# A change to a kernel

A Trainium2 kernel in raw Bass. Each change is traced through the code before it is run; then its result is given, and at the end why.

## The inputs

From the reference program:

~~~python
D_MODEL = 1024
BATCH = 1
SEQ = 512
DEPTH = 1
SB_HEADS = 8
SB_HEAD_DIM = 64
SB_WIDTH = SB_HEADS * SB_HEAD_DIM
SB_BLOCK = 128
GLA_HEADS = 4
GLA_DK = 64
GLA_DV = 128
GLA_KW = GLA_HEADS * GLA_DK
GLA_VW = GLA_HEADS * GLA_DV
GLA_RANK = 16
GLA_TAU = 16.0
GLA_CHUNK = 64
D_FF = 2816
CONV_WIDTH = 3
EPS = 1e-6
IN_SIZES = (SB_WIDTH, SB_WIDTH, SB_WIDTH,
            GLA_KW, GLA_KW, GLA_VW, GLA_VW,
            GLA_RANK,
            D_MODEL, D_MODEL)
IN_TOTAL = sum(IN_SIZES)
DEPTH_2 = 2
N_MIXERS = 2
N_A_LAYERS = (DEPTH_2 + 1) // 2
N_B_LAYERS = DEPTH_2 // 2
CHUNK = 128
GATE_WIDTH = D_MODEL
GATE_GROUPS = 8
GATE_GROUP_DIM = GATE_WIDTH // GATE_GROUPS
WINDOW_DILATIONS = ((128, 1), (512, 4), (2048, 16))
N_DIL_GROUPS = len(WINDOW_DILATIONS)
ATT_HEADS = 8
HEAD_DIM = 64
ATT_WIDTH = ATT_HEADS * HEAD_DIM
N_BUCKETS = 32
MAX_EXACT = N_BUCKETS // 2
REL_MAX_DISTANCE = max(w for w, _ in WINDOW_DILATIONS)
D_FF_2 = 4 * D_MODEL
NEG_INF = -1e30
def setup_inputs(seed=0):
    out = dict(first_inputs(seed))
    for name, value in second_inputs(seed + 1).items():
        if name != "x":
            out[name + "_2"] = value
    return out
def setup_inputs(seed=0):
    import zlib
    import numpy as np
    out = dict(_drawn_inputs(seed))
    spreads = {}
    factors = {'b_gate': 8.0,
     'b_alpha': 2.968,
     'gla_norm_g': 6.777,
     'norm_ffn_g': 3.176,
     'conv_b': 8.0,
     'a_ln_g_2': 2.889,
     'a_ln_b_2': 7.053}
    for name, (base, spread) in spreads.items():
        noise = np.random.default_rng([zlib.crc32(name.encode()), seed]).standard_normal(out[name].shape)
        drawn = base * np.exp(spread * noise) if base else spread * noise
        out[name] = __import__('jax').numpy.asarray(drawn.astype(out[name].dtype))
    for name, factor in factors.items():
        out[name] = (out[name] * factor).astype(out[name].dtype)
    return out
~~~

## The kernel

This version passes the check below. Parts that the changes do not touch are left out, as marked.

~~~python
import math
from contextlib import ExitStack
import numpy as np
import concourse.bass as bass
from concourse import mybir
F32 = mybir.dt.float32
F32R = mybir.dt.float32r
ALU = mybir.AluOpType
ACT = mybir.ActivationFunctionType
AX = mybir.AxisListType.X
P = 128
T = 512
D = 1024
KD = D // P
# ... lines 15 to 19 left out
SLOTS = 4
LOOK = SLOTS - 1
UT = 8
# ... lines 23 to 25 left out
TAU = 16.0
NEG = -1e30
OFF_Q, OFF_K, OFF_V = 0, 512, 1024
# ... lines 29 to 37 stand in the diff
N_GLA, N_SB = len(GLA_UNITS), 24
SB_R, SB_G, SB_Q, SB_V, SB_PAIR = 3, 4, 6, 8, 6
STREAM = [("ga", 1), ("gla", N_GLA), ("sb", N_SB), ("branch", 8), ("wout", 8), ("ffin", 2 * KF), ("ffout", 3 * KD),
          ("cgv", 8), ("cgu", 8), ("cgout", 8),
          ("up00", 16), ("down00", 16), ("up01", 16), ("down01", 16),
          ("dil", 36), ("dilout", 4),
# ... lines 44 to 51 left out
for _name, _n in [("ga", 1), ("gla", N_GLA), ("sb", N_SB), ("branch", 16), ("wout", 8), ("ffin", 2 * KF), ("ffout", 8),
                  ("cgu", 8), ("cgout", 8), ("up00", 16), ("down00", 8), ("up01", 16), ("down01", 8),
                  ("dil", 36), ("dilout", 12), ("up10", 16), ("down10", 8), ("up11", 16), ("down11", 8)]:
    A0[_name] = NA
    NA += _n
X_SPLITS = ["wout", "ffout", "cgout", "down01", "dilout"]
SQUARES = ["start", "wout", "ffout", "cgout", "down01", "dilout", "down11"]
NORMS = [n for n in SQUARES if n != "ffout"]
X0 = {n: KD * (i + 1) for i, n in enumerate(X_SPLITS)}
S0 = {n: KD * (i + (i > SQUARES.index("ffout"))) for i, n in enumerate(SQUARES)}
N0 = {n: i for i, n in enumerate(NORMS)}
# ... lines 63 to 68 left out
G_MIX, G_FFN, G_FIN, G_MIX2, G_MLP2, G_FIN2, G_BG = 0, 1, 2, 3, 5, 7, 8
# ... lines 70 to 72 left out
C_LNG = C_GG + 4
C_LNB = C_LNG + KD
NP = C_LNB + KD
# ... lines 76 to 82 stand in the diff
CGU_BANKS = (6, 7)
SPATIAL_BEHIND = {3: (0,), 4: (1, 2), 5: (3, 4), 6: (5, 6), 7: (7,)}
CO = {0: 0, 1: 512, 3: 896, 2: 1024}
# ... lines 86 to 132 left out
        self.eng, self.sem, self.n, self.i, self.step = eng, sem, 0, None, 0
# ... lines 134 to 144 left out
def build(nc, wst, xT, prm, cst, wup, wsT, bs, rb, onehot, fdram, out):
    es = ExitStack()
    with es:
        def sb(name, shape, dt=F32, st=es):
            return st.enter_context(nc.sbuf_tensor(name, shape, dt))
        def sem(name):
            return es.enter_context(nc.semaphore(name))
        raw = sb("raw", [P, 2, UT * P])
        whi = sb("whi", [P, SLOTS, UT * P], F32R)
        wlo = sb("wlo", [P, SLOTS, UT * P], F32R)
        h = sb("h", [P, KD, T])
        xhi = sb("xhi", [P, KD, T], F32R)
        xlo = sb("xlo", [P, KD, T], F32R)
# ... lines 158 to 166 stand in the diff
        few = sb("few", [P, 32])
        eps, eps2, rtok, rtk = few[:, 0:1], few[:, 1:2], few[:, 4:8], few[:, 8:16]
        PS = es.enter_context(nc.psum_tensor("ps", [P, 8 * T], F32))
        def bank(b, n=1):
            return PS[:, b * T:(b + n) * T]
        with ExitStack() as m1:
            o_gla = sb("o_gla", [P, 4, T], F32, m1)
            with ExitStack() as m:
                sq8 = sb("sq8", [P, KD, T], F32, m)
            gate_a = sb("gate_a", [P, KD, T], F32, m1)
            with ExitStack() as m:
                ga = sb("ga", [16, T], F32, m)
                wu = sb("wu", [16, 2 * P], F32, m)
                smask = sb("smask", [P, T], F32, m)
                gf = sb("gf", [P, 4, T], F32, m)
                gst = sb("gst", [P, 8, P], F32, m)
                gatt = sb("gatt", [P, 2, T], F32, m)
# ... lines 184 to 186 left out
                gatr = sb("gatr", [P, 4, T], F32R, m)
                gstr = sb("gstr", [P, 2, 8, P], F32R, m)
                grm = sb("grm", [P, 4, T], F32, m)
            gate_b = sb("gate_b", [P, KD, T], F32, m1)
            o_sb = sb("o_sb", [P, 3, T], F32, m1)
            with ExitStack() as m:
                sqk = sb("sqk", [P, 4, T], F32R, m)
                svp = sb("svp", [P, 2, 2, NT, P], F32R, m)
                with ExitStack() as m2:
# ... lines 196 to 200 left out
            with ExitStack() as m:
                yf = sb("yf", [P, 2, T], F32, m)
                yr = sb("yr", [P, 2, KD, T], F32R, m)
        with ExitStack() as m:
# ... lines 205 to 210 left out
        with ExitStack() as m:
            wsr = sb("wsr", [P, 2, KD, P], F32R, m)
            wsf = sb("wsf", [P, KD, P], F32, m)
# ... lines 214 to 249 left out
        def gate(f):
# ... lines 251 to 269 left out
        def part_bank(m):
            return bank(PART_BANKS.get(m, (A0["dilout"] + m) % 2))
# ... lines 272 to 292 left out
        def weigh(eng, p, parts):
            return [eng.tensor_tensor(o, o, cAB[:, k, :, p, :].unsqueeze(3).to_broadcast([P, NT, 2, DH]), ALU.mult)
# ... lines 295 to 297 left out
        s_raw = [sem("raw0_loaded"), sem("raw1_loaded")]
# ... lines 299 to 301 left out
        s_par = sem("params_loaded")
        s_h0 = [sem(f"h{m}_loaded") for m in range(KD)]
        s_pin = sem("decay_inputs_loaded")
        s_con = sem("constants_made")
        s_wz = sem("warm_up_zeroed")
        s_cst = sem("constants_loaded")
        s_free = sem("acc_bank_free")
        s_xhi = sem("x_hi_done")
# ... lines 310 to 315 stand in the diff
        s_rbb = sem("inverse_rms_spread")
        s_r = sem("operand_split_done")
        s_dch = sem("vector_chain")
# ... lines 319 to 329 left out
        s_gpe = sem("gla_multiplied")
        s_gdv = sem("gla_vector_done")
# ... lines 332 to 359 left out
        s_wsr = sem("position_weights_split")
# ... lines 361 to 363 left out
        s_cpo = sem("position_weights_masked")
# ... lines 365 to 402 left out
        def mm3_heads(pe, heads, first, done=()):
            for i, (a, b) in enumerate(((0, 0), (1, 0), (0, 1))):
                for x, (o, w, v) in enumerate(heads):
                    ins = pe.matmul(o, w[a], v[b], start=first and i == 0, stop=i == 2, skip_group_check=True)
                    if i == 2 and done:
# ... lines 408 to 420 stand in the diff
                    sp.wait_ge(s_split, at(n - 1, i, 2))
                    sp.dma_start(raw[:, n % 2, :], wst[2 * i + n]).then_inc(s_raw[n % 2], 16)
            for half in range(2):
                for m in range(0, KD, 2):
                    sp.wait_ge(s_fin, KD * half + m + 2)
                    sp.dma_start(out[m:m + 2, :, half_cols(half)].rearrange("k p t -> p k t"),
                                 h[:, m:m + 2, half_cols(half)]).then_inc(s_out, 16)
            sp.wait_ge(s_out, 16 * KD)
        @block.tensor
        def _(pe):
# ... lines 431 to 471 left out
            def loop(name, turns, nu, groups, xs, made, count, before=None, done=0, early=0, own=None):
# ... lines 473 to 481 left out
                else:
# ... lines 483 to 487 left out
                        dense(u, a + 3, groups[3:], xs)
                    else:
# ... lines 490 to 502 stand in the diff
                    pe.wait_ge(s_x, k + 1)
                ins = mm3(pe, bank(j), w_tile(j, k), x_tile(k), k == 0, k == KD - 1)
# ... lines 505 to 511 stand in the diff
                    pe.wait_ge(s_pin, 32)
                pe.wait_ge(s_gdv, 5 if p else 1)
                pe.matmul(bank(7), wu[:, p * P:(p + 1) * P], ga[:, :], start=True, stop=True).then_inc(s_gdm, 1)
            def turn(p):
                pe.wait_ge(s_free, A0["gla"] + GLA_UNITS.index(("vb", p)) + 1)
                pe.wait_ge(s_gdc, 3 * p + 3)
                if p:
                    pe.wait_ge(s_gdv, 9)
                    pe.wait_ge(s_gac, 2)
                for n, src in enumerate((gt[:, 7, :], gf[:, 2, :], gf[:, 3, :])):
                    for t in range(NT):
                        ins = pe.transpose(bank(2 + n)[:, t * P:(t + 1) * P], src[:, t * P:(t + 1) * P], ident)
                    ins.then_inc(s_gpe, 1)
                for t in range(NT):
                    c = slice(t * P, (t + 1) * P)
                    mm3_heads(pe, [(bank(5 + x)[:, c], (gqk[r, 2, c], gqk[r, 3, c]), (gqk[r, 0, c], gqk[r, 1, c]))
                                   for x, r in enumerate(HEAD_ROWS)], t == 0, (s_gpe,) if t == NT - 1 else ())
            def states(p):
                pe.wait_ge(s_gdv, 1 + 8 * p + 3)
                for x in range(2):
# ... lines 532 to 537 left out
                    ins.then_inc(s_gpe, 1)
            def outputs(p, q):
                if q < 2:
                    pe.wait_ge(s_gdv, 1 + 8 * p + 5 + q)
                    for t in range(NT):
                        c = slice(t * P, (t + 1) * P)
                        mm3(pe, bank(5 + q)[:, c], (gtok[:, 2 + 2 * q, c], gtok[:, 3 + 2 * q, c]),
                            (gatr[:, 2 * q, c], gatr[:, 2 * q + 1, c]), t == 0, True, skip_group_check=True)
                for n in {2: range(1, 5), 3: range(5, 8)}.get(q, ()):
                    c = slice(n * GCH, (n + 1) * GCH)
                    mm3_heads(pe, [(bank(5 + x)[:, c], (gstr[r, 0, n, :], gstr[r, 1, n, :]), (gqk[r, 0, c], gqk[r, 1, c]))
                                   for x, r in enumerate(HEAD_ROWS)], False, (s_gpe,) if n == 7 else ())
# ... lines 550 to 556 stand in the diff
                    n = GLA_UNITS.index((what, p))
                    tick = None
                    if before == "outputs":
                        tick = lambda q: outputs(p_before, q)
# ... lines 561 to 564 left out
                elif what == "decay":
                    decay(p)
                elif what == "turn":
                    turn(p)
                elif what == "states":
                    states(p)
                elif what == "norms":
                    norms(p)
# ... lines 573 to 652 left out
            def token_sums():
                pe.wait_ge(s_ss, S0["ffout"] + 2 * KD)
                for n, src in enumerate((ssum2, ssum)):
                    for t in range(NT):
                        ins = pe.matmul(bank(7)[:, NT * n + t:NT * n + t + 1], src[:, t * P:(t + 1) * P], ones[:, 0:1],
# ... lines 658 to 666 left out
            def positions_mixed(g):
                if g == 0:
                    pe.wait_ge(s_r, R0["ug"])
                    pe.wait_ge(s_wsr, 1)
# ... lines 671 to 673 left out
                for t in range(NT):
                    ins = mm3(pe, bank(2 + g % 4)[:, t * P:(t + 1) * P], (vr[:, 0, t, g * P:(g + 1) * P], vr[:, 1, t, g * P:(g + 1) * P]),
                              (wsr[:, 0, g, :], wsr[:, 1, g, :]), t == 0, True, skip_group_check=True)
                ins.then_inc(s_spa, 1)
            for f in range(2):
                for j in range(4):
# ... lines 680 to 693 left out
                                      k == 0, k == KD - 1)
                    ins.then_inc(s_unit, 1)
                    if f == 0 and j == 1:
# ... lines 697 to 706 stand in the diff
                dense(U0["cgu"] + m, A0["cgu"] + m, full(1), x_tile, banks=CGU_BANKS)
                for g in SPATIAL_BEHIND.get(m, ()):
                    positions_mixed(g)
            loop("cgout", 2, 4, full(4), lambda k: (ugh[:, k, :], ugl[:, k, :]), s_r, R0["ug"], early=6)
# ... lines 711 to 730 left out
            def last_sums(half):
                tiles = half_tiles(half)
                for part, (made, count, src) in enumerate(((s_ss, S0["down11"] + KD - 1, ssum),
                                                           (s_sqd, S0["down11"] + KD + half, sq[:, (KD - 1) % 2, :]))):
                    pe.wait_ge(made, count)
                    for t in tiles:
                        ins = pe.matmul(bank(7)[:, t:t + 1], src[:, t * P:(t + 1) * P], ones[:, 0:1], start=part == 0 and t == tiles[0],
                                        stop=part == 1, skip_group_check=True)
                ins.then_inc(s_nmm, 1)
            def last_spread(half):
                tiles = half_tiles(half)
                pe.wait_ge(s_rb, N0["down11"] + 1 + half)
# ... lines 743 to 826 left out
            def out_part(m):
                if m == 0:
                    pe.wait_ge(s_r, R0["dilo"] + 3)
                if m < 4:
                    acc_wait(A0["dilout"] + m)
# ... lines 832 to 870 left out
                xs = x_tile if k else fresh(x_tile, s_x, X0["down01"])
# ... lines 872 to 880 left out
            for m in LAST_PARTS:
                if m < 4:
                    acc_wait(A0["dilout"] + 4 + m)
                ins = mm3(pe, part_bank(m), w_tile(u % SLOTS, m), out_pair(3), m < 4, True)
                ins.then_inc(s_dop if m != LAST_PARTS[-1] else s_unit, 1)
            def first_up_units():
# ... lines 887 to 892 left out
                for k in range(KD):
                    pe.wait_ge(s_x, X0["dilout"] + k + 1)
                    for j in range(2 if k < UP_PAIR else 3):
                        tile(j, k)
                    if k == UP_PAIR - 1:
                        unit_ready(u + 2)
                        pe.wait_ge(s_free, A0["dilout"] + 8)
                        for kk in range(UP_PAIR):
                            tile(2, kk)
                norm("dilout")
# ... lines 903 to 909 left out
            mlp(1, "dilout")
        @block.scalar
        def _(act):
            chain = Chain(act, s_ach)
            def hi(u, i=None, s=0):
                n = u + LOOK
                if n >= NU:
                    return
                act.wait_ge(s_raw[n % 2], at(16 * (n // 2 + 1), i, 8 * s))
                if n >= SLOTS:
                    act.wait_ge(s_unit, at(n - SLOTS + 1, i, s))
                act.activation(whi[:, n % SLOTS, :], raw[:, n % 2, :], ACT.Copy).then_inc(s_hi, 1)
            def x_hi(m, xn, g, sn, i=None, s=0, mi=None):
                hm = h[:, m, :]
                if sn >= 2:
                    act.wait_ge(s_ss, at(sn - 1, i, s))
                if g is not None:
                    act.activation(xhi[:, m, :], hm, ACT.Copy, scale=par[:, 8 * g + m:8 * g + m + 1] if mi is None else
                                   par[:, bass.ds(mi + 8 * g, 1)]).then_inc(s_xhi, 1)
                elif i is not None:
                    act.wait_ge(s_h0[0], 16)
                act.activation(sq[:, sn % 2, :], hm, ACT.Square).then_inc(s_sqd, 1)
            def rms(name):
                act.wait_ge(s_nmm, N0[name] + 1)
                act.activation(rtmp[:, :], bank(7), ACT.Sqrt, bias=eps[:, 0:1], scale=1.0 / D).then_inc(s_nsq, 1)
            def residual(name, turns, nu, ng, g, first=0):
                u, a, sn = U0[name], A0[name], S0[first]
                step = nu // ng if nu >= ng else 1
                with act.Fori(0, turns, 1) as i:
                    for m in range(ng):
                        for j in range(m * step, (m + 1) * step):
                            hi(u + j, i, nu)
# ... lines 942 to 963 stand in the diff
            hi(0)
            rms("start")
            for what, p in GLA_PLAN:
                if (what, p) in GLA_UNITS:
                    hi(U0["gla"] + GLA_UNITS.index((what, p)))
                elif what == "decay":
# ... lines 970 to 974 left out
                    chain(act.activation(gt[:, 1, :], gt[:, 1, :], ACT.Exp, scale=-1.0))
                    act.activation(gt[:, 1, :], gt[:, 1, :], ACT.Ln, bias=1.0).then_inc(s_gad, 1)
                elif what == "cumulate":
                    act.wait_ge(s_gdc, 3 * p + 2)
                    if p:
                        act.wait_ge(s_gdv, 5)
                    act.activation(gt[:, 4, :], gt[:, 2, :], ACT.Exp, scale=1 / TAU)
                    act.activation(gt[:, 5, :], gt[:, 2, :], ACT.Exp, scale=-1 / TAU)
                    act.activation(gt[:, 6, :], gt[:, 3, :], ACT.Exp, scale=1 / TAU).then_inc(s_gad, 1)
                elif what == "norms":
                    for x in range(2):
                        act.wait_ge(s_gpe, 11 * p + 10 + x)
                        act.activation(grm[:, 2 * p + x, :], bank(2 + x), ACT.Sqrt, bias=eps[:, 0:1], scale=1.0 / VG).then_inc(s_gac, 1)
            for j in range(3):
                hi(U0["sb"] + j)
# ... lines 990 to 992 left out
            for p in range(4):
                u = U0["sb"] + SB_PAIR * p
                E = 6 * p
                def sigmoids(x):
# ... lines 997 to 999 left out
                    act.activation(keep(x), z, ACT.Sigmoid, scale=-1.0).then_inc(s_sbk, 1)
                hi(u + SB_R)
                hi(u + SB_G)
# ... lines 1003 to 1035 left out
            with act.Fori(0, 2, 1) as i:
                for m in range(4):
# ... lines 1038 to 1041 left out
                    act.wait_ge(s_ss, at(sn, i, 8))
                    gain = lambda g: par[:, bass.ds(k + 8 * g, 1)]
                    act.activation(xhi[:, k, :], h[:, k, :], ACT.Copy, scale=gain(G_X1)).then_inc(s_xhi, 1)
                    act.activation(sq[:, 0, :], h[:, k, :], ACT.Square).then_inc(s_sqd, 1)
                    act.activation(sq[:, 1, :], h[:, k, :], ACT.Square, scale=gain(G_C1)).then_inc(s_sqd, 1)
            act.dma_start(wsf[:, :, :], wsT).then_inc(s_cld, 16)
# ... lines 1048 to 1051 left out
            for n, e in enumerate((eps2, eps)):
                act.activation(rtk[:, NT * n:NT * n + NT], bank(7)[:, NT * n:NT * n + NT], ACT.Sqrt, bias=e[:, 0:1], scale=1.0 / D).then_inc(s_ctr, 1)
# ... lines 1054 to 1056 left out
            for f in range(2):
# ... lines 1058 to 1061 left out
                for t in range(NT):
                    act.activation(vt[:, t, f * T:(f + 1) * T], bank(CG_BANKS[f][t]), ACT.Gelu, scale=rtk[:, t:t + 1]).then_inc(s_cac, 1)
# ... lines 1064 to 1083 left out
            def mlp(layer, g):
                for half in range(2):
# ... lines 1086 to 1112 left out
                    else:
# ... lines 1114 to 1118 left out
                        def last_square(half):
                            c = half_cols(half)
                            act.wait_ge(s_free, A0[dn] + KD + half)
                            act.activation(sq[:, (KD - 1) % 2, c], h[:, KD - 1, c], ACT.Square).then_inc(s_sqd, 1)
                        def last_rms(half):
                            t = half_tiles(half)
                            act.wait_ge(s_nmm, N0["down11"] + 1 + half)
                            act.activation(rtok[:, t[0]:t[-1] + 1], bank(7)[:, t[0]:t[-1] + 1], ACT.Sqrt, bias=eps[:, 0:1],
                                           scale=1.0 / D).then_inc(s_nsq, 1)
                        act.wait_ge(s_ss, S0[dn] + KD - 2)
# ... lines 1129 to 1174 left out
            for k in range(36):
                hi(U0["dil"] + k)
# ... lines 1177 to 1180 left out
            for m in range(KD):
                if m == 1:
                    hi(U0["dilout"] + 3)
                act.wait_ge(s_free, A0["dilout"] + 4 + m + 1)
                x_hi(m, None, G_MLP2 + 1, S0["dilout"] + m)
            hi(U0["up10"])
            hi(U0["up10"] + 1)
            rms("dilout")
            mlp(1, None)
        @block.vector
        def _(dve):
            chain = Chain(dve, s_dch)
            def lo(u, i=None, s=0):
                n = u + LOOK
# ... lines 1195 to 1197 left out
                dve.tensor_tensor(wlo[:, n % SLOTS, :], raw[:, n % 2, :], whi[:, n % SLOTS, :].bitcast(F32),
                                  ALU.subtract).then_inc(s_split, 1)
            def x_lo(m, xn, g, i=None, s=0, mi=None):
                dve.wait_ge(s_xhi, at(xn + 1, i, s))
# ... lines 1202 to 1207 stand in the diff
                dve.wait_ge(s_rb, N0[name] + 1)
            def split(hi_, lo_, src, sem_=None):
                chain(dve.tensor_copy(hi_, src))
                ins = dve.tensor_tensor(lo_, src, hi_.bitcast(F32), ALU.subtract)
                if sem_ is None:
                    chain(ins)
                else:
                    ins.then_inc(sem_, 1)
            def residual(name, turns, nu, ng, g, own=None):
                u, a = U0[name], A0[name]
                step = nu // ng
                def group(m, b, i=None):
# ... lines 1220 to 1224 left out
                    if g is not None:
                        x_lo(m if i is None else i * ng + m, X0[name] + m, g, i, ng, None if i is None else i * ng + m)
# ... lines 1227 to 1232 left out
            def rows(u, a, dst, i=None, us=0, b=None):
                dve.wait_ge(s_unit, at(u + 1, i, us))
                dve.tensor_tensor(dst, bank(a % 2 if b is None else b), rbc[:, :], ALU.mult).then_inc(s_free, 1)
# ... lines 1236 to 1244 stand in the diff
                    dve.tensor_tensor(ssum[:, :], sq8[:, 0, :], sq8[:, 1, :], ALU.add).then_inc(s_ss, 2)
# ... lines 1246 to 1251 stand in the diff
            rows(U0["ga"], A0["ga"], gt[:, 0, :])
            dve.wait_ge(s_free, 1)
            dve.tensor_copy(ga[:, :], gt[0:16, 0, :]).then_inc(s_gdv, 1)
            def normed(f):
# ... lines 1256 to 1258 left out
                dve.scalar_tensor_tensor(o, o, par[:, C_GG + f:C_GG + f + 1], grm[:, f, :], ALU.mult, ALU.mult).then_inc(s_gdn, 1)
            def outputs(p):
                for x in range(2):
# ... lines 1262 to 1268 stand in the diff
                if (what, p) in GLA_UNITS:
                    n = GLA_UNITS.index((what, p))
                    lo(U0["gla"] + n)
                    dst = gate(p) if what == "gate" else gf[:, ("q", "k", "va", "vb").index(what), :]
                    rows(U0["gla"] + n, A0["gla"] + n, dst, b=START_BANKS.get(n))
                elif what == "cumulate":
                    if p == 0:
                        dve.wait_ge(s_pin, 32)
# ... lines 1277 to 1281 left out
                    dve.tensor_tensor_scan(cum, smask[:, :], gt[:, 0, :], 0.0, ALU.mult, ALU.add).then_inc(s_gdc, 1)
# ... lines 1283 to 1286 left out
                elif what == "scale":
                    dve.wait_ge(s_gad, 2 * p + 2)
                    dve.wait_ge(s_free, A0["gla"] + GLA_UNITS.index(("k", p)) + 1)
                    chain(dve.scalar_tensor_tensor(gt[:, 0, :], gf[:, 0, :], DH ** -0.5, gt[:, 4, :], ALU.mult, ALU.mult))
                    split(gqk[:, 0, :], gqk[:, 1, :], gt[:, 0, :])
                    chain(dve.tensor_tensor(gt[:, 1, :], gf[:, 1, :], gt[:, 5, :], ALU.mult))
                    split(gqk[:, 2, :], gqk[:, 3, :], gt[:, 1, :])
                    dve.tensor_tensor(gt[:, 7, :], gf[:, 1, :], gt[:, 6, :], ALU.mult).then_inc(s_gdc, 1)
                elif what == "turn":
                    for n in range(3):
                        dve.wait_ge(s_gpe, E + 1 + n)
                        split(gtok[:, 2 * n, :], gtok[:, 2 * n + 1, :], bank(2 + n), s_gdv)
                    for x in range(2):
                        dve.wait_ge(s_gpe, E + 4 + x)
                        dve.tensor_copy(gatt[:, x, :], bank(5 + x)).then_inc(s_gat, 1)
                elif what == "states":
                    for x in range(2):
                        r = slice(64 * x, 64 * x + 64)
                        dve.wait_ge(s_gpe, E + 6 + x)
# ... lines 1306 to 1321 left out
            def qk(u, a, p, which=(0, 1), ahead=True):
                for j in which:
# ... lines 1324 to 1329 left out
                    dve.scalar_tensor_tensor(dst, bank((a + j) % 2), DH ** -0.5 if j == 0 else 1.0, rbc[:, :], ALU.mult,
                                             ALU.mult).then_inc(s_free, 1)
# ... lines 1332 to 1343 left out
            for p in range(4):
# ... lines 1345 to 1359 left out
                def broken(x):
# ... lines 1361 to 1365 left out
                    dve.tensor_tensor(b[:, 0:CW - 1], b[:, 0:CW - 1], k[:, 1:CW], ALU.mult).then_inc(s_swt, 1)
# ... lines 1367 to 1405 left out
            for j in range(KD):
# ... lines 1407 to 1411 left out
                if j == 2:
                    dve.wait_ge(s_sob, 3)
                    for k in range(3):
                        split(xhi[:, k, :], xlo[:, k, :], o_sb[:, k, :], s_r)
                dve.wait_ge(s_unit, u + 1)
                for m in range(2):
                    f, a = 2 * j + m, A0["branch"] + 2 * j + m
                    dve.wait_ge(s_sig, f + 1)
                    g = gate((f + KD) % (2 * KD))
                    dve.tensor_tensor(g, g, bank(BRANCH_BANKS[a % 4]), ALU.mult).then_inc(s_free, 1)
                if j >= 4:
                    lo(u)
                    for m in range(2):
                        f = 2 * j + m - KD
                        dve.wait_ge(s_yad, f + 1)
                        split(yr[:, 0, f, :], yr[:, 1, f, :], yf[:, m, :], s_r)
                if j == 2:
                    dve.wait_ge(s_spe, 24)
                    split(xhi[:, 3, :], xlo[:, 3, :], products_bank(3), s_r)
            g_fin = par[:, 8 * G_FIN:8 * G_FIN + KD]
# ... lines 1432 to 1437 stand in the diff
                u, a = U0["ffin"] + 2 * m, A0["ffin"] + 2 * m
                def tap(k):
# ... lines 1440 to 1445 left out
                chain(dve.tensor_scalar(t, apad[:, 2:], tap(2), tap(3), ALU.mult, ALU.add))
                chain(dve.scalar_tensor_tensor(t, apad[:, 1:T + 1], tap(1), t, ALU.mult, ALU.add))
                dve.scalar_tensor_tensor(t, apad[:, 0:T], tap(0), t, ALU.mult, ALU.add).then_inc(s_cv, 1)
# ... lines 1449 to 1452 left out
                chain(dve.tensor_tensor(gl[:, m, :], gl[:, m, :], gs[:, :], ALU.mult))
                k = m if i is None else i * 2 + m
                split(hid[:, 0, k, :], hid[:, 1, k, :], gl[:, m, :], s_r)
# ... lines 1456 to 1470 left out
            dve.wait_ge(s_cpo, 1)
            split(wsr[:, 0, :, :], wsr[:, 1, :, :], wsf[:, :, :], s_wsr)
# ... lines 1473 to 1475 left out
            def first_block_normed(m):
                dve.scalar_tensor_tensor(h[:, m, :], h[:, m, :], par[:, 8 * G_FIN + m:8 * G_FIN + m + 1], bank(6),
                                         ALU.mult, ALU.mult).then_inc(s_h2, 1)
# ... lines 1479 to 1493 left out
            for g in range(KD):
                ins = dve.scalar_tensor_tensor(bsb[:, g, :], bank(4 + g // 4)[:, g % 4 * P:(g % 4 + 1) * P], par[:, C_LNB + g:C_LNB + g + 1],
                                               bsb[:, g, :], ALU.mult, ALU.add)
# ... lines 1497 to 1499 left out
            def layer_norm(t):
                v = vt[:, t, :]
                dve.tensor_scalar(v, v, mv[:, t, 0:1], mv[:, t, 3:4], ALU.subtract, ALU.mult).then_inc(s_lnd, 1)
# ... lines 1503 to 1508 left out
            def gated(g):
# ... lines 1510 to 1514 left out
                dve.scalar_tensor_tensor(m4, b4, par[:, C_LNG + g:C_LNG + g + 1], row, ALU.mult, ALU.add).then_inc(s_sgv, 1)
                dve.wait_ge(s_sgv, g + 1)
                dve.wait_ge(s_gu, g + 1)
                chain(dve.tensor_tensor(rtm[:, g % 2, :], uf[:, g, :], rtm[:, g % 2, :], ALU.mult))
                split(ugh[:, g, :], ugl[:, g, :], rtm[:, g % 2, :], s_r)
# ... lines 1520 to 1531 left out
            for m in range(2, KD):
                u_rows(m)
                if m + 1 < KD:
                    lo(U0["cgu"] + m + 1)
# ... lines 1536 to 1541 stand in the diff
                    up, dn = f"up{layer}{half}", f"down{layer}{half}"
                    k0 = 32 * layer + 16 * half
                    def up_out(m, acc, i=None):
                        dve.wait_ge(s_unit, at(U0[up] + m + 1, i, 4))
                        dve.scalar_tensor_tensor(mr[:, m % 2, :], acc, 0.0, rbc[:, :], ALU.max, ALU.mult).then_inc(s_free, 1)
                    def up_split(m, i=None):
                        dve.wait_ge(s_ms, at(k0 + m + 1, i, 4))
                        k = m if i is None else i * 4 + m
                        split(mh[:, 0, k, :], mh[:, 1, k, :], ms[:, m % 2, :], s_r)
# ... lines 1551 to 1577 left out
                    elif layer == 0:
                        residual_x(dn, g, "down01")
                    else:
                        for m in range(KD - 1):
                            lo(U0[dn] + 2 * m)
                            lo(U0[dn] + 2 * m + 1)
                            dve.wait_ge(s_unit, U0[dn] + 2 * m + 2)
# ... lines 1585 to 1590 stand in the diff
            dve.memset(ohs[32:33, 0:24], NEG).then_inc(s_bdv, 1)
            mlp(0, G_MIX2 + 1)
            def out_of_bank(k):
# ... lines 1594 to 1604 left out
                dve.scalar_tensor_tensor(back, acc, DH ** -0.5 if j == 0 else 1.0, r, ALU.mult,
                                         ALU.mult).then_inc(s_free, 1)
# ... lines 1607 to 1609 left out
                split(dqk[:, o, 2 * j, :], dqk[:, o, 2 * j + 1, :], dst, s_dqk)
# ... lines 1611 to 1617 left out
            def weights(p):
# ... lines 1619 to 1622 left out
                chain(dve.tensor_tensor(dA, dA, c1, ALU.mult))
                chain(dve.tensor_tensor(dB, dB, c2, ALU.mult))
                chain(dve.tensor_tensor(dA, dA, dB, ALU.add))
                chain(dve.reciprocal(c3, dA))
                chain(dve.tensor_tensor(c1, c1, c3, ALU.mult))
                dve.tensor_tensor(c2, c2, c3, ALU.mult).then_inc(s_fac, 1)
# ... lines 1629 to 1633 left out
            def add_part(m, part):
# ... lines 1635 to 1638 left out
                else:
                    dve.wait_ge(s_unit, U0["dilout"] + 4)
                if part and m == 0:
                    dve.wait_ge(s_free, A0["dilout"] + 4)
# ... lines 1643 to 1648 left out
            def attend(tick):
# ... lines 1650 to 1678 left out
                if tick in V_SPLIT_AT:
# ... lines 1680 to 1683 left out
                    split(dvt[:, v % 3, 0, :], dvt[:, v % 3, 1, :], bank(7), s_dvs)
# ... lines 1685 to 1700 left out
            lo(U0["dilout"] + 2)
            add_part(0, 1)
            for m in range(KD):
                if m < KD - 1:
                    add_part(m + 1, 1)
                x_lo(m, X0["dilout"] + m, G_MLP2 + 1)
# ... lines 1707 to 1712 stand in the diff
            def last_add(half):
                hm = h[:, KD - 1, half_cols(half)]
                dve.wait_ge(s_half, half + 1)
                dve.tensor_tensor(hm, hm, half_bank(half), ALU.add).then_inc(s_free, 1)
            def last_inverse(half):
                t = half_tiles(half)
                dve.wait_ge(s_nsq, N0["down11"] + 1 + half)
                dve.reciprocal(rtok[:, t[0]:t[-1] + 1], rtok[:, t[0]:t[-1] + 1]).then_inc(s_rb, 1)
            def last_normed(half, tiles):
                c = half_cols(half)
                dve.wait_ge(s_rbb, half + 1)
                for m in tiles:
                    dve.scalar_tensor_tensor(h[:, m, c], h[:, m, c], par[:, 8 * G_FIN2 + m:8 * G_FIN2 + m + 1], bank(6)[:, c],
                                             ALU.mult, ALU.mult).then_inc(s_fin, 1)
# ... lines 1727 to 1734 left out
        def _(pool):
            chain = Chain(pool, s_pch)
            def sum_squares(name, tiles=KD):
                for m in range(tiles):
                    n = S0[name] + m
                    pool.wait_ge(s_sqd, n + 1)
                    if m == 0:
                        ins = pool.tensor_copy(ssum[:, :], sq[:, 0, :])
                    else:
                        pool.wait_ge(s_ss, n)
                        ins = pool.tensor_tensor(ssum[:, :], ssum[:, :], sq[:, n % 2, :], ALU.add)
                    ins.then_inc(s_ss, 1)
# ... lines 1747 to 1755 left out
            pool.wait_ge(s_gdv, 17)
# ... lines 1757 to 1772 left out
            for f in range(KD):
# ... lines 1774 to 1776 left out
                pool.tensor_tensor(yf[:, f % 2, :], gate(f), gate(KD + f), ALU.add).then_inc(s_yad, 1)
            sum_squares("wout")
            for m in range(KD):
                for n, dst in ((2 * m, ssum), (2 * m + 1, ssum2)):
                    pool.wait_ge(s_sqd, S0["ffout"] + n + 1)
                    if m == 0:
                        ins = pool.tensor_copy(dst[:, :], sq[:, n % 2, :])
                    else:
                        pool.wait_ge(s_ss, S0["ffout"] + n - 1)
                        ins = pool.tensor_tensor(dst[:, :], dst[:, :], sq[:, n % 2, :], ALU.add)
                    ins.then_inc(s_ss, 1)
            pool.wait_ge(s_cld, 32)
            pool.affine_select(out=wsf[:, :, :], in_=wsf[:, :, :], pattern=[[0, KD], [1, P]], compare_op=ALU.is_ge, fill=0.0,
                               base=0, channel_multiplier=-1).then_inc(s_cpo, 1)
# ... lines 1791 to 1891 left out
~~~

## The check

Each version is built for the chip and then run in the instruction-level simulator with its race detector on. The run must end, and the outputs must be finite and agree with the reference within bounds. A version can fail by a data race, a semaphore race, a deadlock, NaN or inf, wrong values, a read of memory that it has not written, or a refusal by the build. The simulator fills memory that was never written with NaN and refuses most reads of bytes that still belong to an earlier tile.

## Change 1, to the kernel above

~~~diff
--- before.py
+++ after.py
@@ -29,9 +29,9 @@
 OFF_GQ, OFF_GK, OFF_GV, OFF_GR, OFF_GA = 1536, 1792, 2048, 2560, 3072
 OFF_G0 = 3088
 OFF_G1 = OFF_G0 + D
-GLA_PLAN = [("q", 0), ("k", 0), ("decay", 0), ("va", 0), ("cumulate", 0), ("vb", 0), ("scale", 0), ("gate", 0),
-            ("turn", 0), ("gate", 1), ("states", 0), ("gate", 2), ("q", 1), ("decay", 1), ("outputs", 0), ("k", 1),
-            ("cumulate", 1), ("va", 1), ("norms", 0), ("scale", 1), ("vb", 1),
+GLA_PLAN = [("q", 0), ("k", 0), ("decay", 0), ("va", 0), ("cumulate", 0), ("vb", 0), ("scale", 0), ("gate", 0), ("gate", 1),
+            ("turn", 0), ("gate", 2), ("states", 0), ("q", 1), ("k", 1), ("decay", 1), ("cumulate", 1), ("outputs", 0), ("va", 1),
+            ("scale", 1), ("vb", 1), ("norms", 0),
             ("gate", 3), ("turn", 1), ("gate", 4), ("states", 1), ("gate", 5), ("normed", 0), ("outputs", 1),
             ("gate", 6), ("normed", 1), ("gate", 7), ("norms", 1)]
 GLA_UNITS = [e for e in GLA_PLAN if e[0] in ("q", "k", "va", "vb", "gate")]
@@ -76,7 +76,7 @@
 G_X1 = -(-NP // KD)
 G_C1 = G_X1 + 1
 START_BANKS = {1: 2, 2: 3}
-WARM = 6
+WARM = 3
 START_WEIGHTS = {0: 0, 1: 1}
 BRANCH_BANKS = (0, 5, 6, 1)
 CG_BANKS = (2, 3, 4, 5), (0, 1, 2, 3)
@@ -158,9 +158,12 @@
         par = sb("par", [P, 224])
         con = sb("con", [P, 2, P])
         ident, ones = con[:, 0, :], con[:, 1, :]
+        onesr = sb("onesr", [P, P], F32R)
         rbc = sb("rbc", [P, T])
         with ExitStack() as m1:
             osr = sb("osr", [P, 4, T], F32R, m1)
+        with ExitStack() as m1:
+            ssr = sb("ssr", [P, 2, T], F32R, m1)
         sq = sb("sq", [P, 2, T])
         rtmp = sb("rtmp", [P, T])
         ssum = sb("ssum", [P, T])
@@ -310,6 +313,7 @@
         s_x = sem("x_split_done")
         s_sqd = sem("square_done")
         s_ss = sem("square_summed")
+        s_ssp = sem("square_sums_split")
         s_nmm = sem("mean_square_multiplied")
         s_nsq = sem("rms_done")
         s_rb = sem("inverse_rms_done")
@@ -408,13 +412,15 @@
                         ins.then_inc(done[0], 1)
         @block.sync
         def _(sp):
-            sp.dma_start(raw[:, 0, :], wst[0]).then_inc(s_raw[0], 16)
-            sp.dma_start(h[:, 1, :], xT[1]).then_inc(s_h0[1], 16)
-            sp.dma_start(raw[:, 1, :], wst[1]).then_inc(s_raw[1], 16)
-            for m in (3, 5, 7):
+            for m in range(KD):
+                if m < 2:
+                    sp.dma_start(raw[:, m, :], wst[m]).then_inc(s_raw[m], 16)
                 sp.dma_start(h[:, m, :], xT[m]).then_inc(s_h0[m], 16)
             sp.wait_ge(s_split, 1)
             sp.dma_start(raw[:, 0, :], wst[2]).then_inc(s_raw[0], 16)
+            sp.dma_start(con[:, :, :], cst[:, 0:2 * P].rearrange("p (a b) -> p a b", a=2)).then_inc(s_cst, 16)
+            sp.dma_start(wu[:, :], wup).then_inc(s_pin, 16)
+            sp.dma_start(smask[:, :], cst[:, 2 * P:2 * P + T]).then_inc(s_pin, 16)
             with sp.Fori(0, (NU - 3) // 2, 1) as i:
                 for j in range(2):
                     n = 3 + j
@@ -490,13 +496,16 @@
                         dense(u, a + 1, groups[1:], xs)
                 with pe.Fori(max(1, done // g), turns, 1) as i:
                     dense(u, a, groups, xs, i, nu, g)
+            def over_partitions(o, hi_, lo_):
+                pe.matmul(o, onesr[:, :], hi_, start=True, stop=False)
+                return pe.matmul(o, onesr[:, :], lo_, start=False, stop=True)
             def norm(name):
-                pe.wait_ge(s_ss, S0[name] + KD)
-                pe.matmul(bank(7), ones, ssum[:, :], start=True, stop=True).then_inc(s_nmm, 1)
+                pe.wait_ge(s_ssp, N0[name] + 1)
+                over_partitions(bank(7), ssr[:, 0, :], ssr[:, 1, :]).then_inc(s_nmm, 1)
             pe.wait_ge(s_wz, 1)
             for _ in range(WARM):
                 pe.matmul(bank(7), sq[:, 0, 0:P], sq[:, 0, :], start=True, stop=True)
-            for j, k in [(0, 0), (0, 1), (1, 0), (1, 1)] + [(j, k) for k in range(2, KD) for j in range(2)]:
+            for k, j in [(k, j) for k in range(KD) for j in range(2)]:
                 if k == 0:
                     unit_ready(j)
                 if j == 0:
@@ -505,7 +514,6 @@
                 if k == KD - 1:
                     ins.then_inc(s_unit, 1)
                 if k == KD - 2 and j:
-                    pe.wait_ge(s_cst, 16)
                     norm("start")
             def decay(p):
                 if p == 0:
@@ -550,7 +558,7 @@
             def norms(p):
                 for x in range(2):
                     pe.wait_ge(s_gdv, 1 + 8 * p + 7 + x)
-                    pe.matmul(bank(2 + x), ones, gatt[:, x, :], start=True, stop=True).then_inc(s_gpe, 1)
+                    over_partitions(bank(2 + x), gatr[:, 2 * x, :], gatr[:, 2 * x + 1, :]).then_inc(s_gpe, 1)
             before = None
             for what, p in GLA_PLAN:
                 if (what, p) in GLA_UNITS:
@@ -697,10 +705,10 @@
                         token_sums()
                     if f == 0 and j == 3:
                         spread()
-            pe.wait_ge(s_cpo, 1)
+            pe.wait_ge(s_wsr, 1)
             pe.wait_ge(s_cac, 4)
             for n in range(2):
-                ins = pe.matmul(bank(4 + n), ones, wsf[:, 4 * n:4 * n + 4, :], start=True, stop=True)
+                ins = over_partitions(bank(4 + n), wsr[:, 0, 4 * n:4 * n + 4, :], wsr[:, 1, 4 * n:4 * n + 4, :])
             ins.then_inc(s_wsm, 1)
             pe.wait_ge(s_h2, KD)
             for m in range(KD):
@@ -942,22 +950,16 @@
                         act.wait_ge(s_free, at(a + m + 1, i, ng))
                         x_hi(i * ng + m, None, g, sn + m, i, ng, i * ng + m)
                 rms(first)
-            act.dma_start(h[:, 0, :], xT[0]).then_inc(s_h0[0], 16)
             act.dma_start(par[:, 0:NP], prm).then_inc(s_par, 16)
-            for m in (2, 4, 6):
-                act.dma_start(h[:, m, :], xT[m]).then_inc(s_h0[m], 16)
-            act.dma_start(con[:, :, :], cst[:, 0:2 * P].rearrange("p (a b) -> p a b", a=2)).then_inc(s_cst, 16)
-            act.dma_start(wu[:, :], wup).then_inc(s_pin, 16)
-            act.dma_start(smask[:, :], cst[:, 2 * P:2 * P + T]).then_inc(s_pin, 16)
             act.wait_ge(s_con, 1)
             chain(act.activation(rtok[:, 0:1], eps[:, 0:1], ACT.Sqrt))
             for m in range(KD):
+                if m in START_WEIGHTS:
+                    hi(START_WEIGHTS[m] - LOOK)
                 act.wait_ge(s_h0[m], 16)
                 if m == 0:
                     act.wait_ge(s_par, 16)
                 act.activation(xhi[:, m, :], h[:, m, :], ACT.Copy, scale=par[:, 8 * G_MIX + m:8 * G_MIX + m + 1]).then_inc(s_xhi, 1)
-                if m in START_WEIGHTS:
-                    hi(START_WEIGHTS[m] - LOOK)
             for m in range(KD):
                 act.activation(sq8[:, m, :], h[:, m, :], ACT.Square).then_inc(s_sqd, 1)
             hi(2 - LOOK)
@@ -1202,6 +1204,9 @@
                 gain = par[:, 8 * g + m:8 * g + m + 1] if mi is None else par[:, bass.ds(mi + 8 * g, 1)]
                 dve.scalar_tensor_tensor(xlo[:, m, :], h[:, m, :], gain, xhi[:, m, :].bitcast(F32), ALU.mult,
                                          ALU.subtract).then_inc(s_x, 1)
+            def sums_split(name):
+                dve.wait_ge(s_ss, S0[name] + KD)
+                split(ssr[:, 0, :], ssr[:, 1, :], ssum[:, :], s_ssp)
             def inverse_rms(name):
                 dve.wait_ge(s_nsq, N0[name] + 1)
                 dve.reciprocal(rbc[:, :], rtmp[:, :]).then_inc(s_rb, 1)
@@ -1236,9 +1241,11 @@
             dve.memset(sq[:, :, :], 0.0).then_inc(s_wz, 1)
             dve.wait_ge(s_par, 16)
             for m in range(KD):
-                x_lo(m, m, G_MIX)
                 if m in START_WEIGHTS:
                     lo(START_WEIGHTS[m] - LOOK)
+                x_lo(m, m, G_MIX)
+            dve.wait_ge(s_cst, 16)
+            chain(dve.tensor_copy(onesr[:, :], ones))
             for m in range(1, KD):
                 dve.wait_ge(s_sqd, m + 1)
                 if m == 1:
@@ -1246,6 +1253,7 @@
                 else:
                     dve.wait_ge(s_ss, m)
                     dve.tensor_tensor(ssum[:, :], ssum[:, :], sq8[:, m, :], ALU.add).then_inc(s_ss, 1)
+            sums_split("start")
             lo(2 - LOOK)
             lo(0)
             inverse_rms("start")
@@ -1262,7 +1270,8 @@
                     dve.wait_ge(s_gpe, 11 * p + 8 + x)
                     o = o_gla[:, 2 * p + x, :]
                     chain(dve.tensor_copy(o, bank(5 + x)))
-                    dve.tensor_tensor(gatt[:, x, :], o, o, ALU.mult).then_inc(s_gdv, 1)
+                    chain(dve.tensor_tensor(gatt[:, x, :], o, o, ALU.mult))
+                    split(gatr[:, 2 * x, :], gatr[:, 2 * x + 1, :], gatt[:, x, :], s_gdv)
             before = None
             for what, p in GLA_PLAN:
                 E = 11 * p
@@ -1432,6 +1441,7 @@
             dve.tensor_tensor(par[:, 8 * G_X1:8 * G_X1 + KD], g_fin, par[:, 8 * G_MIX2:8 * G_MIX2 + KD], ALU.mult)
             dve.tensor_tensor(par[:, 8 * G_C1:8 * G_C1 + KD], g_fin, g_fin, ALU.mult).then_inc(s_gns, 1)
             residual("wout", 2, 4, 4, G_FFN, OUT_BANKS)
+            sums_split("wout")
             inverse_rms("wout")
             chain(dve.memset(apad[:, 0:2], 0.0))
             def hidden_tile(m, i=None):
@@ -1536,6 +1546,7 @@
                 for g in SPATIAL_BEHIND.get(m, ()):
                     gated(g)
             residual("cgout", 2, 4, 4, G_MLP2)
+            sums_split("cgout")
             inverse_rms("cgout")
             def mlp(layer, g):
                 for half in range(2):
@@ -1585,6 +1596,7 @@
                             hm = h[:, m, :]
                             dve.tensor_tensor(hm, hm, bank((A0[dn] + m) % 2), ALU.add).then_inc(s_free, 1)
                 if layer == 0:
+                    sums_split("down01")
                     inverse_rms("down01")
             def residual_x(dn, g, name):
                 residual(dn, 2, 8, 4, g)
@@ -1707,6 +1719,7 @@
                 if m == 2:
                     lo(U0["dilout"] + 3)
             lo(U0["up10"])
+            sums_split("dilout")
             lo(U0["up10"] + 1)
             inverse_rms("dilout")
             mlp(1, None)
~~~

### Trace

1. The diff, hunk by hunk.
 - `GLA_PLAN` is reordered. Gate 1 comes before turn 0, `("k", 1)` before decay 1, cumulate 1 before outputs 0, and norms 0 after vb 1.
 - `WARM` goes from 6 to 3 (PE reads of `sq[:, 0, :]`, writes to bank 7).
 - New SBUF: `onesr` [128,128] F32R, and `ssr` [128,2,512] F32R inside its own `ExitStack`, directly before `sq`. New semaphore `s_ssp`.
 - The sync queue takes over the `h`, `con`, `wu` and `smask` loads. The ACT queue keeps `par`.
 - `norm` and `norms` use `over_partitions` with `onesr`. PE drops its wait on `s_cst`. The start loop is ordered by k, then j.
 - The position sums read `wsr` and wait on `s_wsr`.
 - ACT and DVE call `hi`/`lo` before the x split.
 - DVE gains `sums_split` for start, wout, cgout, down01 and dilout, the `onesr` copy, and a split into `gatr` in `outputs`.

2. DMA move. Sync issues raw0, h0, raw1, h1, then h2 to h7, and waits `s_split >= 1`. That increment comes from DVE's `lo(-3)` (n = 0), which needs `s_par` (ACT queue), raw0 and `hi(-3)`. None of these needs `con`. Sync then loads raw0 again, `con`, `wu` and `smask`. DVE waits `s_cst >= 16` only after all its `x_lo` calls, so no cycle forms. PE and DVE readers of `wu` and `smask` still wait `s_pin >= 32`.

3. Removed PE wait on `s_cst`. Is `onesr` or `ident` read too early? DVE waits `s_cst`, makes `onesr` under `chain`, and later raises `s_ssp`. PE waits `s_ssp >= 1` in `norm("start")` before its first use of `onesr`, and the transposes with `ident` come later on PE. The semaphore path closes it.

4. Counts of the start sum. `s_ss` gets 2 at m = 1 and 1 for each of m = 2..7, which makes 8. `S0["start"] + KD` = 0 + 8. `s_ssp` then becomes 1, and `N0["start"] + 1` = 1. Later, `N0` is wout 1, cgout 2, down01 3, dilout 4, and `sums_split` is called in that order, giving 2, 3, 4, 5. The last norm uses `last_sums`, not `norm`. These counts hold.

5. Deadlock at start. PE at k = 6, j = 1 waits `s_ssp >= 1`. DVE before that split waits only on `s_par`, the hi semaphore for units 0 and 1 (below `SLOTS`, so no slot reuse), `s_xhi`, `s_cst`, `s_sqd` and its own `s_dch` and `s_ss`. ACT reaches the eight squares with no PE wait, since `hi` waits `s_unit` only for n >= 4. No cycle appears.

6. Where does `ssr` live? It is entered in `with ExitStack() as m1:`, and that block closes right after it. Space is given back as for `osr`, so the next allocation, `sq = sb("sq", [P, 2, T])`, starts at the same base. `ssr` is 2 × 512 × 4 = 4096 bytes and `sq` is 4096 bytes. So `ssr[:, 0, :]` covers `sq[:, 0, :]` and `ssr[:, 1, :]` covers `sq[:, 1, :]`. Every `sums_split` therefore writes over `sq`, and every earlier user of `sq` must be ordered before it.

7. Later norms under that overlap. For wout, `s_ss >= S0["wout"] + KD` means Pool has consumed all eight squares, so ACT has written them. The next ACT write to `sq` comes after `rms("wout")`, which waits `s_nmm` from the PE matmul that read `ssr`. Cgout, down01 and dilout also put `rms` before the next square. These close. `osr` overlays the same bytes, but its use lies in the attention part, after the start norm that `rbc` depends on; its writing lines are left out.

8. Start norm under that overlap. Users of `sq` before `sums_split("start")` are the DVE memset (`s_wz`) and the warm-up: `pe.matmul(bank(7), sq[:, 0, 0:P], sq[:, 0, :], ...)`, three times. The ACT squares here go to `sq8`. Does anything order those PE reads before DVE's `split(ssr[:, 0, :], ...)`? The warm-up matmuls increment nothing. After them PE runs `unit_ready`, waits and `mm3` for k = 0..6 with no increment, since `s_unit` is raised only at `k == KD - 1`. PE's first increment of any kind is `s_nmm` in `norm("start")`, and that itself follows the wait for `s_ssp`.
 So no semaphore can carry PE's progress to DVE, directly or through ACT, Pool or sync, before DVE writes `ssr`. The engines have their own instruction streams and synchronize only through semaphores (the Trainium skill, "Trainium Architecture — The Big Picture"). The hidden lines of `lo` cannot change this, because PE raises nothing they could wait for. The PE read of `sq[:, 0, :]` and the DVE write of the same bytes are unordered.

9. Was this pair present before the change? The old `norm` read `ssum` directly, and DVE's start code wrote `ssum`, which lies after `sq` and `rtmp` and does not overlap `sq[:, 0, :]`. The first later writer of `sq` came after PE increments. The race is new. Fewer warm-up matmuls shorten the time but add no edge.

10. `gatr` reuse. DVE waits `s_gpe >= 11p + 8 + x`, raised by PE's last outputs matmul per head. The reads of `gatr` by `mm3` for q < 2 are earlier on PE, and matmuls complete in program order (the Trainium skill, "TensorE: Matmul & The Clock Gate"). `split(..., s_gdv)` raises once per x as before, so 8p + 8 and 8p + 9 hold. For p = 1, DVE has waited `s_gpe` 17 and 18 in states 1, past norms 0 at 10 and 11.

11. Reordered plan. PE `decay(1)` needs `s_gdv >= 5`; states 0 precedes it on DVE. Cumulate 1 on DVE needs ACT decay 1, which follows PE decay 1; none needs outputs 0. Scale 1 rewrites `gqk` after DVE's `outputs(0)`, which waits for the last matmuls of PE's `outputs(0, q)` ticks. Norms 0 precedes turn 1, so `s_gac >= 2` is reachable. Units 1 and 2 are still `("k", 0)` and `("va", 0)`, so `START_BANKS` holds.

12. Position sums. `wsr` is split by DVE after `s_cpo` and raises `s_wsr`; PE waits `s_wsr >= 1`. Each product has 4 × 128 = 512 columns, one bank. `start` and `stop` are set on separate matmuls of one group. F32R operands with hi and lo parts match the existing `mm3` scheme, so accuracy is kept.

13. Weighing. Counts, the reordered plan and the removed `s_cst` wait all close. One fault stands: `ssr` overlays `sq`, and DVE's first write to `ssr[:, 0, :]` has no semaphore path from the three warm-up reads of `sq[:, 0, :]`. In time the reads are likely long finished, so values would be right, but a detector that follows semaphore order should report the pair. The forecast is a data race at the start norm, with a remaining chance that the detector judges only by actual overlap.

Verdict before the run: it fails with a data race (chance of passing: 22 in 100).

### Result

The version failed with a data race.

~~~text
RaceCondition: Single-core race (core 0)
WRITE(ssr) without proper synchronization with prior op READ(sq) which is PE instruction #3, but this WRITE is only synchronized with PE instructions through #0.
Prior Instruction I-116 :  PE Matmult out=[dt.float32@ps_set+3584:[[4096, 128], [1, 512]]] in=[dt.float32@sq_set:[[1024, 128], [1, 512]], dt.float32@sq_set:[[1024, 128], [1, 128]]] start_tensor_calc=True stop_tensor_calc=True tile_size=(128, 128) tile_position=(0, 0) 
Current Instruction I-10730 : DVE TensorCopy wait:S[square_summed]>=8 out=[dt.float32r@ssr_set:[[1024, 128], [1, 512]]] in=[dt.float32@ssum_set:[[512, 128], [1, 512]]]  update:S[vector_chain]++1
~~~

## Trying a fix

Step 8 found this: the DVE TensorCopy that writes `ssr` after `square_summed` >= 8 overlaps `sq`, read by PE #3, the last of `WARM` = 3; "through #0" means no PE progress reaches DVE. A repair can signal the last warm-up and make DVE wait.

~~~diff
--- before.py
+++ after.py
@@ -505,5 +505,6 @@
             pe.wait_ge(s_wz, 1)
             for _ in range(WARM):
-                pe.matmul(bank(7), sq[:, 0, 0:P], sq[:, 0, :], start=True, stop=True)
+                ins = pe.matmul(bank(7), sq[:, 0, 0:P], sq[:, 0, :], start=True, stop=True)
+            ins.then_inc(s_wz, 1)
             for k, j in [(k, j) for k in range(KD) for j in range(2)]:
                 if k == 0:
@@ -1254,4 +1255,5 @@
                     dve.wait_ge(s_ss, m)
                     dve.tensor_tensor(ssum[:, :], ssum[:, :], sq8[:, m, :], ALU.add).then_inc(s_ss, 1)
+            dve.wait_ge(s_wz, 2)
             sums_split("start")
             lo(2 - LOOK)
~~~

The last warm-up raises `s_wz` to 2, and DVE waits for that before it writes `ssr`; matmuls complete in order, so all three reads are covered. PE raises it only after its own wait for 1, so the count is not racy, and the warm-up needs nothing later from DVE, so no cycle forms. No space is added. The remaining risk is a fault hidden behind this one, most likely in the reordered plan, whose lines are partly left out. Chance of passing: 80 in 100.

The patched version passed the check.

The run confirms that the new edge removes the reported race and that no other fault shows in the simulator; the patched version was not run on a chip. It is a cure: DVE now waits for the warm-up reads. Allocating `ssr` outside the inner `ExitStack` would instead take it off the bytes of `sq`, for 4096 more bytes per partition; this was not run, and the printed lines do not show whether that space is free.

## Why change 1 failed

Reused bytes need a semaphore path from an old reader on another engine to the new writer. The message supplies this rule; the Trainium skill's architecture page states that engines synchronize only through semaphores. Before the change the only DVE write to those bytes in the printed start code was the `memset` of `sq`, which the warm-up waits for.

On a chip the values are likely unharmed (not run): the warm-up results go to bank 7, which nothing printed reads before `over_partitions` overwrites it with `start=True`. Only the checker objects.

The trace in hindsight. The forecast was right. Step 8 decided it, on the overlap that step 6 computed, and step 9 holds for the earlier kernel. The doubt left in step 13, whether the detector judges only by actual overlap in time, is settled: it follows semaphore order. Apart from the added DVE wait, the start-up waits, the reordered plan, the `gatr` reuse and the `wsr` sums stand unchanged in the patched version, whose run as a whole passed in the simulator, though none was tested alone. Steps 7 and 11 leaned partly on left-out lines, for `osr` and for the `outputs` ticks.

To carry over. When a new SBUF buffer is scoped so that it overlays an existing one, list every read and write of the old bytes, those by the first writer's own engine, DMAs and dummy warm-up matmuls included, and check that each is ordered before the first writer of those bytes in the new buffer, for example by a semaphore increment that this writer waits for, directly or through other engines, or, for compute on its own engine, by an explicit drain. Where the old buffer is written again later, check the uses of the new one in the same way, as step 7 does.
